# A change to a kernel

A Trainium2 kernel in raw Bass. Each change is traced through the code before it is run; then its result is given, and at the end why.

## The inputs

From the reference program:

~~~python
D_MODEL = 1024
BATCH = 1
SEQ = 256
DEPTH = 2
N_MIXERS = 2
N_ATTN_LAYERS = (DEPTH + 1) // 2
N_SGU_LAYERS = DEPTH // 2
N_HEADS = 16
N_KV_HEADS = 4
HEAD_DIM = 64
Q_PER_KV = N_HEADS // N_KV_HEADS
WINDOW = 128
BLOCK = 128
Q_DIM = N_HEADS * HEAD_DIM
KV_DIM = N_KV_HEADS * HEAD_DIM
QKV_DIM = Q_DIM + 2 * KV_DIM
ALIBI_MAX_BIAS = 8.0
CHUNK = 128
SGU_HALF = 3 * D_MODEL
N_SGU_GROUPS = 8
SGU_GROUP_DIM = SGU_HALF // N_SGU_GROUPS
D_FF = 2816
CONV_WIDTH = 3
EPS = 1e-6
DEPTH_2 = 1
D_SSM = D_MODEL
SSM_HEAD_DIM = 64
SSM_HEADS = D_SSM // SSM_HEAD_DIM
SSM_GROUPS = 2
SSM_STATE = 128
CONV_WIDTH_2 = 5
D_XBC = D_SSM + 2 * SSM_GROUPS * SSM_STATE
ATTN_HEAD_DIM = 64
ATTN_HEADS = D_MODEL // ATTN_HEAD_DIM
ATTN_KV_HEADS = 4
D_ATTN = ATTN_HEADS * ATTN_HEAD_DIM
D_KV = ATTN_KV_HEADS * ATTN_HEAD_DIM
D_MIX = D_SSM + D_ATTN
D_FF_2 = 4 * D_MODEL
IN_SIZES = (D_SSM, D_XBC, 2 * SSM_HEADS, D_ATTN, D_KV, D_KV)
D_IN = sum(IN_SIZES)
_drawn_inputs = setup_inputs
def setup_inputs(seed=0):
    out = dict(first_inputs(seed))
    for name, value in second_inputs(seed + 1).items():
        if name != "x":
            out[name + "_2"] = value
    return out
def setup_inputs(seed=0):
    import zlib
    import numpy as np
    out = dict(_drawn_inputs(seed))
    spreads = {}
    factors = {'sgu_ln_g': 3.365,
     'sgu_ln_b': 8.0,
     'ffn_conv_b': 3.192,
     'conv_b_2': 8.0,
     'd_skip_2': 5.5,
     'ssm_norm_2': 2.898,
     'attn_sink_2': 8.0,
     'norm_mlp_post_2': 3.059}
    for name, (base, spread) in spreads.items():
        noise = np.random.default_rng([zlib.crc32(name.encode()), seed]).standard_normal(out[name].shape)
        drawn = base * np.exp(spread * noise) if base else spread * noise
        out[name] = __import__('jax').numpy.asarray(drawn.astype(out[name].dtype))
    for name, factor in factors.items():
        out[name] = (out[name] * factor).astype(out[name].dtype)
    return out
~~~

## The kernel

This version passes the check below. Parts that the changes do not touch are left out, as marked.

~~~python
import math
from collections import namedtuple
import concourse.bass as bass
import numpy as np
from concourse import mybir
F32 = mybir.dt.float32
F32R = mybir.dt.float32r
ACT = mybir.ActivationFunctionType
ALU = mybir.AluOpType
AX = mybir.AxisListType
P = 128
SEQ = 256
TT = SEQ // P
D = 1024
# ... lines 15 to 17 left out
REP = HEADS // KV_HEADS
# ... lines 19 to 22 left out
HEAD_AT = [REP * (2 * (t // REP) + half) + t % REP for t in range(QT) for half in range(2)]
# ... lines 24 to 26 left out
SGT = SG // P
# ... lines 28 to 38 left out
N_SGV = N_FFN0 + 3 * FT
# ... lines 40 to 42 left out
N_MIX = N_FFN1 + 3 * FT
N_Z = N_MIX + XT + QT + KVT + 2
N_WO2 = N_Z + KT
N_MLP = N_WO2 + 2 * KT
UNITS = N_MLP + 2 * MT
# ... lines 48 to 54 left out
M_SINK1, M_SINK2, M_BV, M_DTB, M_ALOG, M_SKIP, M_BS, MISC = np.cumsum(
# ... lines 56 to 58 left out
FAR = 1e30
def build(nc, w, x_in, cols_in, misc_in, tables_in, rows_in, ws_in, wdt_in, out):
# ... lines 61 to 73 left out
    misc = sb("misc", [P, MISC])
# ... lines 75 to 79 left out
    st = sb("st", [P, 96])
    pad = sb("pad", [P, 2, SEQ + 4])
    arena = sb("arena", [P, 16640])
    ps = nc.alloc_psum_tensor("ps", [P, 8, 512], F32)
# ... lines 84 to 98 left out
    unit_used = sem("unit_used")
# ... lines 100 to 111 left out
    def lo_of(dve, n, i=0):
        s = n % RING
        dve.wait_ge(hi_done, n + 1 + RING * i)
        dve.tensor_tensor(w_lo[:, s, :], raw[:, s, :], w_hi[:, s, :].bitcast(F32),
                          ALU.subtract).then_inc(lo_done, 1)
    act_at, dve_at = [0], [0]
    def hi_to(act, n):
        while act_at[0] <= min(n, UNITS - 1):
            hi_of(act, act_at[0])
            act_at[0] += 1
# ... lines 122 to 156 left out
        for tt in tiles:
# ... lines 158 to 166 left out
    pre_sems = signals("pre", "sum mean root inv scaled turned hi lo")
    post_sems = signals("post", "tile0 term sum root inv added")
    next_sems = signals("next", "sum root inv turned hi lo row row_out")
    Norm = namedtuple("Norm", "n sum mean root inv scaled turned hi lo")
    Pre = namedtuple("Pre", "lo base")
    Update = namedtuple("Update", "n n_last tile0 term sum root inv added next")
    ROW = cut(16384, SEQ)
    EPS_COL = st[:, 90:91]
    def turn_pe(pe, q, base=4):
        for k in range(KT):
            if k % 4 == 0:
                pe.wait_ge(q.scaled, 2 * TT * q.n + TT * (k // 4 + 1))
            for tt in range(TT):
                mm = pe.transpose(turned(k, base)[:, tt * P:(tt + 1) * P], ybuf[:, tt, k * P:(k + 1) * P], ident)
            if k % 2:
                mm.then_inc(q.turned, 1)
# ... lines 183 to 186 left out
    def norm_squares(act, q, view, done, c0):
        for tt in range(TT):
# ... lines 189 to 191 left out
            act.activation(junk[:, :], view(tt), ACT.Square,
                           accum_out=st[:, c0 + tt:c0 + tt + 1]).then_inc(q.sum, 1)
    def norm_root(act, q, c0):
        act.wait_ge(q.mean, q.n + 1)
        act.activation(st[:, c0 + 4:c0 + 6], st[:, c0 + 2:c0 + 4], ACT.Sqrt).then_inc(q.root, 1)
# ... lines 197 to 199 left out
    def norm_mean(dve, q, c0):
        dve.wait_ge(q.sum, TT * (q.n + 1))
        dve.tensor_scalar(st[:, c0 + 2:c0 + 4], st[:, c0:c0 + 2], 1.0 / D, EPS,
                          ALU.mult, ALU.add).then_inc(q.mean, 1)
    def norm_inverse(dve, q, c0):
        dve.wait_ge(q.root, q.n + 1)
        dve.reciprocal(st[:, c0 + 6:c0 + 8], st[:, c0 + 4:c0 + 6]).then_inc(q.inv, 1)
        dve.wait_ge(q.inv, q.n + 1)
# ... lines 208 to 210 left out
    def scale_dve(dve, q, c0, src):
        for h in range(2):
            c = slice(h * D // 2, (h + 1) * D // 2)
            for tt in range(TT):
                dve.tensor_scalar(ybuf[:, tt, c], src[:, tt, c], st[:, c0 + 6 + tt:c0 + 7 + tt], None,
                                  ALU.mult).then_inc(q.scaled, 1)
    def turned(k, base=4):
# ... lines 218 to 220 left out
    def halves_act(act, q, g, base=4, tiles=range(KT)):
        for k in tiles:
            act.wait_ge(q.turned, KT // 2 * q.n + k // 2 + 1)
            act.activation(a_hi[:, k, :], turned(k, base), ACT.Copy, scale=gain(g, k)).then_inc(q.hi, 1)
    def halves_dve(dve, q, g, base=4):
        for k in range(KT):
            dve.wait_ge(q.hi, KT * q.n + k // 2 * 2 + 2)
            dve.scalar_tensor_tensor(a_lo[:, k, :], turned(k, base), gain(g, k),
                                     a_hi[:, k, :].bitcast(F32), ALU.mult,
                                     ALU.subtract).then_inc(q.lo, 1)
    def update(n, n_last):
        return Update(n, n_last, *post_sems, next_sems)
# ... lines 233 to 258 left out
    def turn_tile_pe(pe, u, tt):
        for k in range(KT):
            if k % 4 == 0:
                pe.wait_ge(u.added, 4 * u.n + 2 * tt + k // 4 + 1)
            pe.transpose(spun(tt, k), x[:, tt, k * P:(k + 1) * P], ident).then_inc(u.next.turned, 1)
    def row_pe(pe, u, bank):
        for tt in range(TT):
            pe.wait_ge(u.next.inv, TT * u.n + tt + 1)
            mm = pe.matmul(ps[:, bank, tile(tt)], st[:, 14 + tt:15 + tt].to_broadcast([P, P]), ident,
                           start=True, stop=True)
        mm.then_inc(u.next.row, 1)
    def row_dve(dve, rows, bank):
        dve.wait_ge(next_sems.row, rows)
        dve.tensor_copy(ROW, ps[:, bank, 0:SEQ]).then_inc(next_sems.row_out, 1)
        dve.wait_ge(next_sems.row_out, rows)
    def post_act(act, u, tt):
        acc_ready(act, u, tt)
        act.activation(junk[:, :], acc[tt], ACT.Square,
                       accum_out=st[:, tt:tt + 1]).then_inc(u.sum, 1)
        act.wait_ge(u.sum, TT * u.n + tt + 1)
        act.activation(st[:, 4 + tt:5 + tt], st[:, tt:tt + 1], ACT.Sqrt, bias=EPS_COL,
                       scale=1.0 / D).then_inc(u.root, 1)
    def next_act(act, u, tt):
        act.wait_ge(u.added, 4 * u.n + 2 * tt + 2)
        act.activation(junk[:, :], x[:, tt, :], ACT.Square,
                       accum_out=st[:, 8 + tt:9 + tt]).then_inc(u.next.sum, 1)
        act.wait_ge(u.next.sum, TT * u.n + tt + 1)
        act.activation(st[:, 12 + tt:13 + tt], st[:, 8 + tt:9 + tt], ACT.Sqrt, bias=EPS_COL,
                       scale=1.0 / D).then_inc(u.next.root, 1)
    def hi_tile_act(act, u, tt, g, tiles=range(KT)):
        for k in tiles:
            act.wait_ge(u.next.turned, KT * (TT * u.n + tt) + spun_with(tt, k))
            act.activation(a_hi[:, k, tile(tt)], spun(tt, k), ACT.Copy,
                           scale=gain(g, k)).then_inc(u.next.hi, 1)
    def lo_tile_dve(dve, u, tt, g):
        for k in range(KT):
            dve.wait_ge(u.next.hi, KT * (TT * u.n + tt) + spun_with(tt, k))
            dve.scalar_tensor_tensor(a_lo[:, k, tile(tt)], spun(tt, k), gain(g, k),
                                     a_hi[:, k, tile(tt)].bitcast(F32), ALU.mult,
                                     ALU.subtract).then_inc(u.next.lo, 1)
    def add_dve(dve, u, tt, r):
# ... lines 300 to 303 left out
        for h in range(2):
            dve.tensor_tensor(ybuf[:, tt, half(h)], acc[tt][:, half(h)], row[:, r % 2, half(h)],
                              ALU.mult).then_inc(u.term, 1)
            if h == 0:
                dve.wait_ge(u.root, TT * u.n + tt + 1)
                dve.reciprocal(st[:, 6 + tt:7 + tt], st[:, 4 + tt:5 + tt]).then_inc(u.inv, 1)
                dve.wait_ge(u.inv, TT * u.n + tt + 1)
            dve.wait_ge(u.term, 4 * u.n + 2 * tt + h + 1)
            dve.scalar_tensor_tensor(x[:, tt, half(h)], ybuf[:, tt, half(h)], st[:, 6 + tt:7 + tt],
                                     x[:, tt, half(h)], ALU.mult, ALU.add).then_inc(u.added, 1)
    def half(h):
        return slice(h * D // 2, (h + 1) * D // 2)
    def next_inverse(dve, u, tt):
        dve.wait_ge(u.next.root, TT * u.n + tt + 1)
        dve.reciprocal(st[:, 14 + tt:15 + tt], st[:, 12 + tt:13 + tt]).then_inc(u.next.inv, 1)
    def update_act(act, u, g, following, early):
        act.preload_act_table(ACT.Sqrt)
        post_act(act, u, 0)
        hi_tile_act(act, u, 0, g)
        post_act(act, u, 1)
        if early:
            hi_to(act, u.n_last + 3)
            hi_tile_act(act, u, 1, g)
            hi_to(act, u.n_last + 4)
            next_act(act, u, 0)
        else:
            next_act(act, u, 0)
            hi_tile_act(act, u, 1, g)
        next_act(act, u, 1)
        if following is not None:
            act.preload_act_table(following)
        hi_to(act, u.n_last + RING)
    def update_dve(dve, u, g, r, early, rows=None):
# ... lines 337 to 346 left out
        if rows is not None:
            row_dve(dve, rows, 1)
        lo_to(dve, u.n_last + RING)
    def last_update_act(act, u):
        act.preload_act_table(ACT.Sqrt)
        for tt in range(TT):
            post_act(act, u, tt)
    def last_update_dve(dve, u, r):
        for tt in range(TT):
# ... lines 356 to 373 left out
    def ffn_pe(pe, f, n0, u, following, turn_early=True):
        features(pe, n0, ps[:, 0, 0:SEQ], pre=after(u))
        row_pe(pe, u, 1)
# ... lines 377 to 379 left out
        pe.wait_ge(next_sems.row_out, f_row[f])
# ... lines 381 to 414 left out
    def ffn_pool(pool, f):
        pool.wait_ge(next_sems.row_out, f_row[f])
# ... lines 417 to 421 left out
    def ffn_dve_step(dve, f, n0, layer, t, i, split):
# ... lines 423 to 432 left out
        dve.tensor_scalar(F_CV[:, b, :], pad[:, b, 0:SEQ], col(0), col(3), ALU.mult,
                          ALU.add).then_inc(f.conv, 1)
        for k in (1, 2):
            dve.wait_ge(f.conv, 3 * t + k + 6 * i)
            dve.scalar_tensor_tensor(F_CV[:, b, :], pad[:, b, k:k + SEQ], col(k), F_CV[:, b, :],
                                     ALU.mult, ALU.add).then_inc(f.conv, 1)
# ... lines 439 to 445 left out
        dve.tensor_tensor(a_lo[:, f_slot(t), :], F_PR[:, b, :], a_hi[:, f_slot(t), :].bitcast(F32),
                          ALU.subtract).then_inc(f.lo, 1)
# ... lines 448 to 460 left out
    def ffn_act(act, f, n0):
        ffn_run(act, lambda t, i, s: ffn_act_step(act, f, n0, t, i, s), hi_of, hi_to, act_at, n0)
# ... lines 463 to 475 left out
    def qk1_dve(dve, j):
# ... lines 477 to 479 left out
        dve.tensor_scalar(dst, ps[:, qk_bank(j), 0:SEQ], cols[:, C_BQK + j:C_BQK + j + 1],
                          1.0 if is_k else DH ** -0.5, ALU.add, ALU.mult).then_inc(at1.qk, 1)
    def v1_dve(dve):
        dve.wait_ge(unit_used, N_QKV1 + QKT + 2)
        for tt in range(TT):
            dve.tensor_tensor(A_V[:, tt, :], ps[:, 6 + tt, 0:256], misc[:, M_BV:M_BV + 256],
                              ALU.add).then_inc(at1.v, 1)
# ... lines 487 to 494 left out
    def attn_sems(name):
        return signals(name, "qk v scores biased stat exp den norm0 norm1 turned copied out hi lo")
# ... lines 497 to 499 left out
    def attn_pe(pe, q, first):
# ... lines 501 to 513 left out
        def turn(h):
# ... lines 515 to 522 left out
            mm.then_inc(q.turned, 1)
# ... lines 524 to 540 left out
    def attn_act(act, q, first):
        seen, at, width = attn_plan(first)
        def exponentials(g, heads=range(REP)):
            if heads[0] == 0:
# ... lines 545 to 547 left out
                act.activation(stq[:, g % 2, 3, :], stq[:, g % 2, 2, :], ACT.Exp).then_inc(q.exp, 1)
            for r in heads:
                for b in range(TT):
                    s = A_S[:, g % 3, r, at[b]:at[b] + P * len(seen[b])]
                    k = b * REP + r
                    act.activation(s, s, ACT.Exp, bias=stq[:, g % 2, 1, k:k + 1],
                                   accum_out=stq[:, g % 2, 4, k:k + 1]).then_inc(q.exp, 1)
        def copy(h):
            act.wait_ge(q.turned, h + 1)
# ... lines 557 to 564 left out
    def attn_normalise(eng, q, first, g, b, done):
        seen, at, width = attn_plan(first)
        s = A_S[:, g % 3, :, at[b]:at[b] + P * len(seen[b])]
        inv = stq[:, g % 2, 6, b * REP:(b + 1) * REP].rearrange("p (r a) -> p r a", a=1)
        eng.wait_ge(q.den, 2 * g + 2)
        eng.tensor_tensor(s, s, inv.to_broadcast([P, REP, P * len(seen[b])]), ALU.mult).then_inc(done, 1)
# ... lines 571 to 573 left out
    def attn_dve(dve, q, first, m_sink):
        seen, at, width = attn_plan(first)
        dist = tab[:, T_D1:T_D1 + width] if first else tab[:, T_D2:T_D2 + width]
        def maxima(g):
            if g >= 3:
                dve.wait_ge(q.turned, REP * (g - 2))
            if g >= 2:
                dve.wait_ge(q.exp, 9 * (g - 1))
            stat = lambda k: stq[:, g % 2, k, :]
            for r in range(REP):
                h = REP * g + r
                dve.wait_ge(q.scores, h + 1)
                dve.scalar_tensor_tensor(A_S[:, g % 3, r, 0:width], dist, -SLOPE[h],
                                         ps[:, r, 0:width], ALU.mult, ALU.add).then_inc(q.biased, 1)
# ... lines 588 to 593 left out
            sink = misc[:, m_sink + REP * g:m_sink + REP * (g + 1)]
            both = sink.rearrange("p (a r) -> p a r", a=1).to_broadcast([P, TT, REP])
            two = lambda k: stat(k).rearrange("p (b r) -> p b r", b=TT)
            dve.tensor_tensor(two(0), two(0), both, ALU.max).then_inc(q.stat, 1)
            dve.wait_ge(q.stat, 5 * g + 3)
            dve.tensor_scalar(stat(1), stat(0), -1.0, None, ALU.mult).then_inc(q.stat, 1)
            dve.tensor_tensor(two(2), both, two(0), ALU.subtract).then_inc(q.stat, 1)
        def divide(g):
            stat = lambda k: stq[:, g % 2, k, :]
            dve.wait_ge(q.exp, 9 * (g + 1))
            dve.tensor_tensor(stat(5), stat(4), stat(3), ALU.add).then_inc(q.den, 1)
# ... lines 605 to 608 left out
            dve.reciprocal(stat(6), stat(5)).then_inc(q.den, 1)
            attn_normalise(dve, q, first, g, 0, q.norm0)
        def low(g):
            dve.wait_ge(q.hi, g + 1)
            t = KT + 2 * g
            dve.tensor_tensor(a_lo[:, t:t + 2, :].rearrange("p a b -> p (a b)"), ps[:, 6 + g % 2, :],
                              a_hi[:, t:t + 2, :].rearrange("p a b -> p (a b)").bitcast(F32),
                              ALU.subtract).then_inc(q.lo, 1)
# ... lines 617 to 626 left out
    def bias1_dve(dve):
        dve.wait_ge(bias_hi, 2)
        dve.tensor_tensor(B_LO, row[:, 0, :], B_HI.bitcast(F32), ALU.subtract).then_inc(bias_lo, 1)
# ... lines 630 to 636 left out
    def attn1_pe(pe):
# ... lines 638 to 665 left out
        held_pe(pe, updates[0], [(N_WO1 + k, KT + k) for k in range(KT - HELD, KT)],
                lambda slot: pe.wait_ge(at1.lo, (slot - KT) // 2 + 1), False, True)
    def attn1_act(act):
        at = attn_act(act, at1, True)
        hi_to(act, N_QKV1 + 10)
        at.exponentials(0)
        hi_to(act, N_QKV1 + 13)
        at.exponentials(1)
        hi_to(act, N_WO1 + RING - 1)
# ... lines 675 to 737 left out
    def sgu_pe(pe, u):
# ... lines 739 to 749 left out
        row_pe(pe, u, 6)
# ... lines 751 to 764 left out
        pe.wait_ge(next_sems.row_out, 2)
# ... lines 766 to 786 left out
        held_pe(pe, updates[2], [(N_SGO + j, s_slot(j)) for j in range(SGT - HELD, SGT)], held_ready, False, True)
    def s_slot(j):
        return KT + (j % 3 if j < SGT - 1 else 3)
    def sgu_act(act):
        hi_to(act, N_SGV + 5)
        for c in range(SGC):
# ... lines 793 to 796 left out
            hi_to(act, N_SGV + 4 * c + 8)
            for tt in range(TT):
                act.wait_ge(unit_used, N_SGV + 4 * c + 4)
                if c == 0:
                    act.wait_ge(next_sems.inv, TT * updates[1].n + tt + 1)
                act.activation(G_V[:, tt, c * 512:(c + 1) * 512], ps[:, VB[c % 3][tt], :],
                               ACT.Gelu_apprx_tanh, scale=st[:, 14 + tt:15 + tt],
                               accum_out=lns[:, L_SUM + 6 * tt + c:L_SUM + 6 * tt + c + 1]).then_inc(g_sem.v, 1)
            hi_to(act, N_SGV + 4 * c + 9)
# ... lines 806 to 834 left out
        def straight_pair(p):
            pair(p, 0, lambda j: hi_to(act, N_SGU + 2 * p + 6 + j))
# ... lines 837 to 862 left out
        for j in range(19, SGT):
# ... lines 864 to 867 left out
            hi_to(act, min(N_SGO + j + 5, N_FFN1 + 1))
    def sgu_dve(dve):
# ... lines 870 to 875 left out
        row_dve(dve, 2, 6)
        lo_to(dve, N_SGV + 4 * SGC - 1 + 6)
        dve.wait_ge(g_sem.v, 2 * SGC)
        dve.tensor_reduce(lns[:, L_TOT:L_TOT + 2], lns[:, L_SUM:L_SUM + 12].rearrange("p (a b) -> p a b", a=2),
                          AX.X, ALU.add).then_inc(g_sem.stat, 1)
# ... lines 881 to 887 left out
        dve.wait_ge(g_sem.square, 12)
        dve.tensor_reduce(lns[:, L_VSUM:L_VSUM + 2], lns[:, L_SQ:L_SQ + 12].rearrange("p (a b) -> p a b", a=2),
                          AX.X, ALU.add).then_inc(g_sem.stat, 1)
        dve.wait_ge(g_sem.stat, 3)
        dve.tensor_scalar(lns[:, L_VAR:L_VAR + 2], lns[:, L_VSUM:L_VSUM + 2], 1.0 / SG, EPS,
                          ALU.mult, ALU.add).then_inc(g_sem.stat, 1)
        dve.wait_ge(g_sem.root, 1)
        dve.reciprocal(lns[:, L_INV:L_INV + 2], lns[:, L_ROOT:L_ROOT + 2]).then_inc(g_sem.stat, 1)
        dve.wait_ge(g_sem.stat, 5)
        dve.tensor_tensor(lns[:, L_SHIFT:L_SHIFT + 2], lns[:, L_INV:L_INV + 2], lns[:, L_NEG:L_NEG + 2],
                          ALU.mult).then_inc(g_sem.stat, 1)
        pair_row(2)
        lo_to(dve, N_SGU + 11)
        def gate(j, i=0):
            b = j % 3
            c = C_LN + 2 * j
            g = cols[:, c:c + 1] if isinstance(i, int) else cols[:, bass.ds(c + 12 * i, 1)]
            u = G_U[:, j, :] if isinstance(i, int) else \
                G_U[:, bass.ds(j + 6 * i, 1), :].rearrange("p a t -> p (a t)")
            dve.wait_ge(g_sem.mixed, j + 1 + 6 * i)
            dve.wait_ge(g_sem.affine, 2 * j + 2 + 12 * i)
            if j >= 3:
                dve.wait_ge(g_sem.lo, j - 2 + 6 * i)
            dve.scalar_tensor_tensor(G_PR[:, b, :].rearrange("p (c t) -> p c t", c=TT),
                                     ps[:, 4 + b, 0:SEQ].rearrange("p (c t) -> p c t", c=TT), g,
                                     G_AFF[:, b:b + 1, :].to_broadcast([P, TT, P]), ALU.mult,
                                     ALU.add).then_inc(g_sem.gated, 1)
            dve.wait_ge(g_sem.gated, j + 1 + 6 * i)
            dve.tensor_tensor(G_PR[:, b, :], G_PR[:, b, :], u, ALU.mult).then_inc(g_sem.product, 1)
        def low(j, i=0):
            dve.wait_ge(g_sem.hi, j + 1 + 6 * i)
            dve.tensor_tensor(a_lo[:, s_slot(j), :], G_PR[:, j % 3, :],
                              a_hi[:, s_slot(j), :].bitcast(F32), ALU.subtract).then_inc(g_sem.lo, 1)
        with dve.Fori(0, SGT // 6 - 2) as i:
            for p in range(3, 6):
                pair_row(p, i)
                for k in range(2):
                    lo_of(dve, N_SGU + 2 * p + 6 + k, i)
        dve_at[0] = N_SGO
        pair_row(9)
        gate(0)
        gate(1)
        lo_to(dve, N_SGO + 1)
        low(0)
        pair_row(10)
        gate(2)
        lo_to(dve, N_SGO + 3)
        pair_row(11)
        lo_to(dve, N_SGO + 5)
        low(1)
        with dve.Fori(0, 3) as i:
            for j in range(1, 7):
                gate(j + 2, i)
                lo_of(dve, N_SGO + j + 5, i)
                low(j + 1, i)
        dve_at[0] = N_SGO + 24
        for j in range(19, SGT):
            if j + 2 < SGT:
                gate(j + 2)
            lo_to(dve, min(N_SGO + j + 5, N_FFN1 + 1))
            if j + 1 < SGT:
                low(j + 1)
    def sgu_pool(pool):
        def affine(j):
            b, c, g = j % 3, C_LN + 2 * j + 1, j // 3
            if j >= 3:
                pool.wait_ge(g_sem.gated, j - 2)
            pool.tensor_tensor(G_AFF[:, b, :], G_R[:, g, :], cols[:, c:c + 1].to_broadcast([P, P]),
                               ALU.mult).then_inc(g_sem.affine, 1)
            pool.wait_ge(g_sem.affine, 2 * j + 1)
            pool.tensor_tensor(G_AFF[:, b, :], G_AFF[:, b, :], misc[:, M_BS + g * P:M_BS + (g + 1) * P],
                               ALU.add).then_inc(g_sem.affine, 1)
# ... lines 960 to 966 stand in the diff
    S_CV, S_SL = cut(12288, 2, SEQ), cut(12800, 2, SEQ)
    S_Z = cut(12288, TT, D)
    x_sem = signals("xbc", "copied conv silu turned moved")
    def xbc_dst(j):
        return S_SL[:, j % 2, :] if j < 8 else S_F[:, j - 8, :]
    def x_unit(j):
        return N_MIX + 2 + (2 * j if j < QKT else j + QKT)
    def x_bank(j):
        return 4 + j % 2
    V_BANKS = (0, 3)
    def mixer_in_pe(pe, u, q):
        def turn(j):
            pe.wait_ge(x_sem.silu, j + 1)
            if j >= 2:
                pe.wait_ge(x_sem.moved, j - 1)
            for tt in range(TT):
                mm = pe.transpose(ps[:, 6 + j % 2, tt * P:(tt + 1) * P],
                                  xbc_dst(j)[:, tt * P:(tt + 1) * P], ident)
            mm.then_inc(x_sem.turned, 1)
        def v(tt, pre):
            for h in range(2):
                tokens(pe, N_MIX + h, [ps[:, b, 0:256] for b in V_BANKS], 4 * h, 4, 256, pre=pre, tiles=(tt,))
# ... lines 989 to 1001 stand in the diff
                dt_sums_pe(pe)
            if j < QKT:
                if j == 0:
                    pe.wait_ge(next_sems.row_out, 4)
                elif j == 1:
                    pe.wait_ge(q.v, TT)
# ... lines 1008 to 1015 stand in the diff
            dst = S_X[:, :, j * P:(j + 1) * P] if j < 8 else S_B[:, :, (j - 8) * P:(j - 7) * P]
# ... lines 1017 to 1044 stand in the diff
            dve.tensor_tensor(pad[:, b, 2:2 + SEQ], ps[:, x_bank(j), 0:SEQ], ROW, ALU.mult).then_inc(x_sem.copied, 1)
            dve.wait_ge(x_sem.copied, j + 1)
            if j >= 2:
                dve.wait_ge(x_sem.silu, j - 1)
            dve.tensor_scalar(S_CV[:, b, :], pad[:, b, 0:SEQ], cols[:, c:c + 1], cols[:, c + 5:c + 6],
                              ALU.mult, ALU.add).then_inc(x_sem.conv, 1)
            for k in range(1, 5):
# ... lines 1052 to 1060 stand in the diff
                dve.scalar_tensor_tensor(dst, ps[:, 2 + j % 2, 0:SEQ], DH ** -0.5 if j < QT else 1.0, ROW,
                                         ALU.mult, ALU.mult).then_inc(q.qk, 1)
    dts = sb("dts", [P, 12, 64])
    ex = sb("ex", [P, 4, HEADS])
    ea = sb("ea", [P, 32])
    d_sem = signals("dt", "w_hi w_lo product moved turned step exp ln sums decay")
    V_A, V_NEG, V_E, V_U, V_L, V_D, V_EQ, V_D2, V_RD, V_T, V_DT, V_DA = range(12)
    DT_T = cut(2048, SEQ)
    def dt_pe(pe):
        pe.wait_ge(d_sem.w_lo, 1)
        for k in range(KT):
            mm = three(pe, ps[0:32, 1, 0:SEQ], wdt_hi[:, k, :], wdt_lo[:, k, :], a_hi[:, k, :], a_lo[:, k, :],
                       k == 0, k == KT - 1)
        mm.then_inc(d_sem.product, 1)
    def dt_turn_pe(pe):
        pe.wait_ge(d_sem.moved, 1)
        for tt in range(TT):
            mm = pe.transpose(ps[:, 1, SEQ + 32 * tt:SEQ + 32 * (tt + 1)], DT_T[0:32, tt * P:(tt + 1) * P],
                              ident[0:32, 0:32])
        mm.then_inc(d_sem.turned, 1)
    def dt_move_act(act):
        act.wait_ge(d_sem.product, 1)
        act.activation(DT_T[0:32, :], ps[0:32, 1, 0:SEQ], ACT.Copy).then_inc(d_sem.moved, 1)
    def dt_sums_pe(pe):
        pe.wait_ge(d_sem.step, 13)
        da = dts[:, V_DA, :].rearrange("p (a b) -> p a b", a=TT)
        for n, (m, c, d) in enumerate(((gt, 0, 0), (lt, 1, 1), (ge, 0, 1), (le, 1, 0))):
            mm = pe.matmul(ps[:, 1, 128 + 16 * n:144 + 16 * n], m, da[:, c, 16 * d:16 * d + 16],
                           start=True, stop=True)
        mm.then_inc(d_sem.sums, 1)
    def dt_act(act):
# ... lines 1092 to 1097 stand in the diff
        act.wait_ge(d_sem.sums, 1)
        act.activation(ex[:, :, :].rearrange("p a b -> p (a b)"), ps[:, 1, 128:192], ACT.Exp).then_inc(d_sem.decay, 1)
    def dt_dve(dve):
        v = lambda k: dts[:, k, :]
        two = lambda k: v(k).rearrange("p (a b) -> p a b", a=TT)
        row32 = lambda t, o: t[:, o:o + 32].rearrange("p (a b) -> p a b", a=1).to_broadcast([P, TT, 32])
        step = [0]
        def then(ins):
# ... lines 1106 to 1128 stand in the diff
        return v.rearrange("p (h a) -> p h a", a=1).to_broadcast([P, n, width])
    def eight(v):
        return v.rearrange("p (h e) -> p h e", h=8)
    def y_of(n):
        return ybuf[:, n % 2, (n // 2) * 512:(n // 2 + 1) * 512]
    def x_of(n):
        return S_X[:, n % 2, (n // 2) * 512:(n // 2 + 1) * 512]
    def ssd_pool(pool):
        pool.wait_ge(d_sem.step, 13)
        for b in range(16):
            k, q, d = b // 4, b // 2 % 2, b % 2
            g, c = k // 2, k % 2
            if b >= 2:
                pool.wait_ge(s_sem.diff, b - 1)
            o = 32 * c + 16 * d + 8 * g + 4 * q
            mask = (gt, lt)[d].rearrange("p (a b) -> p a b", a=1).to_broadcast([P, 4, P])
            pool.tensor_tensor(S_LA[:, b % 2, :].rearrange("p (h t) -> p h t", h=4), mask,
                               heads_bc(dts[:, V_DA, o:o + 4], 4, P), ALU.mult).then_inc(s_sem.la, 1)
            if b % 2 and 3 <= b <= 9:
                n = (b - 3) // 2
                pool.wait_ge(x_sem.moved, XT - 2)
                pool.tensor_tensor(eight(y_of(n)), eight(x_of(n)),
                                   heads_bc(misc[:, M_SKIP + 8 * (n // 2):M_SKIP + 8 * (n // 2) + 8], 8, DH),
                                   ALU.mult).then_inc(s_sem.skipped, 1)
    def ssd_pe(pe):
        def diff(b):
            pe.wait_ge(s_sem.la, b + 1)
            if b >= 2:
                pe.wait_ge(s_sem.exp, b - 1)
            for h in range(4):
                mm = pe.matmul(ps[:, 4 + b % 2, h * P:(h + 1) * P], S_LA[:, b % 2, h * P:(h + 1) * P],
                               (le, ge)[b % 2], start=True, stop=True)
            mm.then_inc(s_sem.diff, 1)
        def products(k):
            g, c = k // 2, k % 2
            t = slice(c * P, (c + 1) * P)
            if k >= 1:
                pe.wait_ge(s_sem.cb_out, 2 * k)
            pe.matmul(ps[:, 6, 0:P], S_F[:, g, t], S_F[:, 2 + g, t], start=True,
                      stop=True).then_inc(s_sem.cb, 1)
        def diagonal(j):
            k, q = j // 2, j % 2
            c = k % 2
            pe.wait_ge(s_sem.pair, j + 1)
            if k >= 2:
                pe.wait_ge(s_sem.t, c + 1)
            for h in range(4):
                o = (4 * q + h) * DH
                mm = pe.matmul(ps[:, c, o:o + DH], S_E[:, 2 * (j % 2), h * P:(h + 1) * P],
                               x_of(k)[:, o:o + DH], start=True, stop=True)
            mm.then_inc(s_sem.y, 1)
        def state(k):
            g, c = k // 2, k % 2
            pe.wait_ge(s_sem.xdd, k + 1)
            if k >= 1:
                pe.wait_ge(s_sem.state_out, k)
            pe.matmul(ps[:, 7, :], S_B[:, c, g * P:(g + 1) * P], S_XDD, start=True,
                      stop=True).then_inc(s_sem.state, 1)
        def off(k):
            g, c = k // 2, k % 2
            pe.wait_ge(s_sem.state_out, k + 1)
            if g:
                pe.wait_ge(s_sem.scaled, 2 - c)
            pe.matmul(ps[:, 2 + (1 - c), :], S_F[:, 2 + g, (1 - c) * P:(2 - c) * P], S_ST[:, c, :],
                      start=True, stop=True).then_inc(s_sem.off, 1)
        pe.wait_ge(x_sem.moved, XT - 2)
        pe.wait_ge(x_sem.copied, XT)
        pe.wait_ge(at2.qk, QKT)
        for k in range(4):
            products(k)
            diff(4 * k)
            diff(4 * k + 1)
            state(k)
# ... lines 1202 to 1208 left out
    def ssd_act(act):
        act.wait_ge(x_sem.silu, XT)
        for k in range(4):
            g = k // 2
            for b in range(4 * k, 4 * k + 4):
# ... lines 1214 to 1216 left out
                act.activation(S_E[:, b % 4, :], ps[:, 4 + b % 2, :], ACT.Exp).then_inc(s_sem.exp, 1)
# ... lines 1218 to 1232 left out
    def ssd_dve(dve):
        def outputs(g):
            for n in (2 * g, 2 * g + 1):
                dve.wait_ge(s_sem.y, 2 * n + 2)
                dve.wait_ge(s_sem.scaled, n + 1)
                dve.tensor_tensor(S_T[:, n % 2, :], S_T[:, n % 2, :], ps[:, n % 2, :], ALU.add).then_inc(s_sem.t, 1)
            for n in (2 * g, 2 * g + 1):
                dve.wait_ge(s_sem.t, n + 1)
                dve.wait_ge(s_sem.skipped, n + 1)
                dve.tensor_tensor(y_of(n), y_of(n), S_T[:, n % 2, :], ALU.add).then_inc(s_sem.comb, 1)
        dve.wait_ge(d_sem.decay, 1)
        for k in range(4):
# ... lines 1245 to 1248 left out
            dve.tensor_tensor(decayed[:, k % 2, :], dts[:, V_DT, o:o + 8], ex[:, c, 8 * g:8 * g + 8],
# ... lines 1250 to 1261 left out
            for q in range(2):
                for d in range(2):
                    b = 4 * k + 2 * q + d
                    dve.wait_ge(s_sem.exp, b + 1)
                    for h in range(4):
                        e = S_E[:, b % 4, h * P:(h + 1) * P]
                        t = 32 * c + 16 * d + 8 * g + 4 * q + h
                        ins = dve.scalar_tensor_tensor(e, e, dts[:, V_DT, t:t + 1], S_CB[:, k % 2, d, :],
# ... lines 1270 to 1272 left out
                dve.tensor_tensor(S_E[:, 2 * q, :], S_E[:, 2 * q, :], S_E[:, 2 * q + 1, :],
                                  ALU.add).then_inc(s_sem.pair, 1)
# ... lines 1275 to 1280 left out
    def z_act(act, c):
        for tt in range(TT):
            act.wait_ge(unit_used, N_Z + 4 * c + 4)
            act.activation(S_Z[:, tt, c * 512:(c + 1) * 512], ps[:, 4 + 2 * c + tt, :],
                           ACT.Silu, scale=st[:, 14 + tt:15 + tt]).then_inc(z_sem.silu, 1)
    def z_dve(dve):
        dve.wait_ge(z_sem.silu, 4)
        for tt in range(TT):
# ... lines 1289 to 1295 left out
    def attn2_pe(pe):
        at = attn_pe(pe, at2, False)
        pe.wait_ge(s_sem.exp, 16)
# ... lines 1299 to 1332 left out
        held_pe(pe, updates[4], [(N_WO2 + k, k) for k in range(2 * KT - HELD, 2 * KT)], lambda slot: None, False, True)
    def attn2_act(act):
        at = attn_act(act, at2, False)
        hi_to(act, N_Z + 7)
# ... lines 1337 to 1353 left out
        hi_to(act, N_WO2 + 1)
# ... lines 1355 to 1363 left out
        hi_to(act, N_WO2 + 4)
        at.high(2)
        for h in range(HEADS - REP, HEADS):
            at.copy(h)
            hi_to(act, N_WO2 + h - (HEADS - REP) + 5)
# ... lines 1369 to 1401 left out
    def mlp_pe(pe, u, following):
# ... lines 1403 to 1410 left out
        row_pe(pe, u, 1)
        up(1)
        up(2)
        pe.wait_ge(next_sems.row_out, 5)
# ... lines 1415 to 1424 left out
    def mlp_act(act):
# ... lines 1426 to 1432 left out
        mlp_steps(act, step, hi_of, hi_to, act_at)
    def mlp_dve(dve):
        def step(t, i, split):
# ... lines 1436 to 1442 left out
            dve.tensor_tensor(a_lo[:, m_slot(t), :], M_PR[:, t % 3, :], a_hi[:, m_slot(t), :].bitcast(F32),
                              ALU.subtract).then_inc(m_sem.lo, 1)
# ... lines 1445 to 1458 left out
    updates = [update(n, begins - 1) for n, begins in enumerate((N_FFN0, N_SGV, N_FFN1, N_MIX, N_MLP, UNITS))]
# ... lines 1460 to 1463 left out
    with nc.Block() as block:
        @block.sync
        def _(sp):
            for tt in range(TT):
                sp.dma_start(x[:, tt, :], x_rows[:, tt, :]).then_inc(x_loaded[tt], 16)
            for s in range(RING):
                sp.dma_start(raw[:, s, :], w[s]).then_inc(raw_loaded[s], 16)
            with sp.Fori(0, UNITS // RING - 1) as i:
                for s in range(RING):
                    sp.wait_ge(lo_done, s + 1 + RING * i)
                    sp.dma_start(raw[:, s, :], w[bass.ds(i * RING + RING + s, 1)].rearrange("a p n -> p (a n)")
                                 ).then_inc(raw_loaded[s], 16)
            for n in range(2 * TT):
                sp.wait_ge(post_sems.added, 4 * 5 + n + 1)
                sp.dma_start(out_rows[:, n // 2, half(n % 2)], x[:, n // 2, half(n % 2)]).then_inc(out_done, 16)
            sp.wait_ge(out_done, 16 * 2 * TT)
        @block.gpsimd
        def _(pool):
            def load_row(r):
                pool.dma_start(row[:, r % 2, :], rows_in[r:r + 1, :].to_broadcast([P, D])).then_inc(row_loaded[r % 2], 16)
            def updated(u):
                pool.wait_ge(post_sems.added, 4 * (u + 1))
            pool.memset(pad[:], 0.0).then_inc(pad_ready, 1)
            pool.memset(EPS_COL, EPS).then_inc(pad_ready, 1)
            attn_pool(pool, at1, True, range(2))
            load_row(0)
            for view, src in ((wdt[:], wdt_in), (tab[:, P:T_D1], tables_in[:, P:T_D1]),
                              (tab[:, T_D2:], tables_in[:, T_D2:]),
                              (misc[:, M_BS:], misc_in[:, M_BS:].to_broadcast([P, MISC - M_BS]))):
                pool.dma_start(view, src).then_inc(late_loaded, 16)
            load_row(1)
            pool.dma_start(G_WS, ws_in).then_inc(ws_loaded, 16)
            attn_pool(pool, at1, True, range(2, KV_HEADS))
            pool.wait_ge(late_loaded, 64)
            pool.wait_ge(ws_loaded, 16)
            pool.tensor_tensor(G_WS, G_WS, le.rearrange("p (a b) -> p a b", a=1).to_broadcast([P, GROUPS, P]),
                               ALU.mult).then_inc(g_sem.masked, 1)
            pool.wait_ge(bias_lo, 1)
            load_row(2)
            updated(0)
            load_row(3)
            ffn_pool(pool, ffn[0])
            updated(1)
            load_row(4)
            sgu_pool(pool)
            updated(2)
            load_row(5)
            ffn_pool(pool, ffn[1])
            updated(3)
            load_row(6)
            ssd_pool(pool)
            attn_pool(pool, at2, False)
            updated(4)
        @block.scalar
        def _(act):
            act.dma_start(ident, tables_in[:, T_ID:T_ID + P]).then_inc(ident_loaded, 16)
            act.dma_start(cols[:], cols_in).then_inc(cols_loaded, 16)
            act.preload_act_table(ACT.Sqrt)
            norm_act(act, first, lambda tt: x[:, tt, :], lambda tt: (x_loaded[tt], 16), 8)
            hi_to(act, 1)
            act.wait_ge(cols_loaded, 16)
            halves_act(act, first, 0)
            act.dma_start(tab[:, T_D1:T_D2], tables_in[:, T_D1:T_D2]).then_inc(early_loaded, 16)
            act.dma_start(misc[:, 0:M_BS], misc_in[:, 0:M_BS].to_broadcast([P, M_BS])).then_inc(early_loaded, 16)
            hi_to(act, 5)
            attn1_act(act)
            act.wait_ge(late_loaded, 64)
            act.activation(wdt_hi[:], wdt[:], ACT.Copy).then_inc(d_sem.w_hi, 1)
            hi_to(act, N_FFN0 + 1)
            act.wait_ge(pad_ready, 2)
            update_act(act, updates[0], 1, ACT.Gelu_apprx_tanh, False)
            ffn_act(act, ffn[0], N_FFN0)
            update_act(act, updates[1], 2, ACT.Gelu_apprx_tanh, True)
# ... lines 1537 to 1543 stand in the diff
            attn2_act(act)
            hi_to(act, N_MLP + 1)
            update_act(act, updates[4], 5, None, False)
            mlp_act(act)
            last_update_act(act, updates[5])
        @block.vector
        def _(dve):
            norm_dve(dve, first, 8)
            scale_dve(dve, first, 8, x)
            lo_to(dve, 1)
            dve.wait_ge(cols_loaded, 16)
            halves_dve(dve, first, 0)
            attn1_dve(dve)
            dve.wait_ge(d_sem.w_hi, 1)
            dve.tensor_tensor(wdt_lo[:], wdt[:], wdt_hi[:].bitcast(F32), ALU.subtract).then_inc(d_sem.w_lo, 1)
            lo_to(dve, N_FFN0 + 1)
            update_dve(dve, updates[0], 1, 1, False, 1)
            dve.wait_ge(pad_ready, 2)
            ffn_dve(dve, ffn[0], N_FFN0, 0)
            update_dve(dve, updates[1], 2, 2, True)
            sgu_dve(dve)
            update_dve(dve, updates[2], 3, 3, False, 3)
            ffn_dve(dve, ffn[1], N_FFN1, 1)
            update_dve(dve, updates[3], 4, 4, False)
            mixer_in_dve(dve, at2, updates[3])
            lo_to(dve, N_Z + 5)
            ssd_dve(dve)
            attn2_dve(dve)
            lo_to(dve, N_MLP + 1)
            update_dve(dve, updates[4], 5, 5, False, 5)
            mlp_dve(dve)
            last_update_dve(dve, updates[5], 6)
        @block.tensor
        def _(pe):
            keep_warm(pe, WARM_FIRST, 7, ident_loaded, 16)
            for tt in range(TT):
                keep_warm(pe, WARM_FIRST, 7, first.sum, tt + 1)
            turn_pe(pe, first)
            attn1_pe(pe)
            def settle(u, *tiles):
                keep_warm(pe, WARM, 0, u.sum, TT * u.n + 2)
                keep_warm(pe, WARM, 0, u.inv, TT * u.n + 2)
                for tt in tiles:
                    turn_tile_pe(pe, u, tt)
            settle(updates[0], 1)
            ffn_pe(pe, ffn[0], N_FFN0, updates[0], updates[1])
            sgu_pe(pe, updates[1])
            settle(updates[2], 1)
            ffn_pe(pe, ffn[1], N_FFN1, updates[2], updates[3])
            mixer_in_pe(pe, updates[3], at2)
            ssd_pe(pe)
            attn2_pe(pe)
            settle(updates[4], 1)
            mlp_pe(pe, updates[4], updates[5])
def head_order():
    return np.concatenate([np.arange(h * DH, (h + 1) * DH) for h in HEAD_AT])
def as_features(m):
    k, n = m.shape
    return m.reshape(KT, P, n // P, P).transpose(2, 1, 0, 3).reshape(n // P, P, KT * P)
def as_tokens(m, width):
    k, n = m.shape
    nk = UNIT // width
    v = m.reshape(KT // nk, nk, P, n // width, width).transpose(3, 0, 2, 1, 4)
    return v.reshape(-1, P, UNIT)
def as_rows(m):
    return m.reshape(-1, P, D)
def interleave(groups):
    return np.stack(groups, 1).reshape(-1, P, UNIT)
def lagged(ins, outs):
    n = len(outs)
    return np.concatenate([interleave([a[:2] for a in ins]), interleave([*(a[2:n - 2] for a in ins), outs[:n - 4]]),
                           interleave([a[n - 2:] for a in ins]), outs[n - 4:]])
def ffn_units(w_in, w_out):
# ... lines 1617 to 1621 left out
def tables():
# ... lines 1623 to 1625 left out
    before = np.where(f > p, p + P - f, FAR)
# ... lines 1627 to 1630 left out
    return np.concatenate([*masks, own, before, own, *near], 1).astype(np.float32)
def kernel(**inputs):
# ... lines 1633 to 1639 left out
    build(nc, *(aps[n] for n in ("w", "x", "cols", "misc", "tables", "rows", "ws", "wdt")), out)
    r = run_bass_kernel_spmd(nc, [{"in_" + n: a for n, a in arrays.items()}], core_ids=[0])
    return r.results[0]["out"].reshape(1, SEQ, D)
def layouts(v):
# ... lines 1644 to 1669 left out
    ln = np.stack([v["sgu_ln_g"][0], v["sgu_ln_b"][0]]).reshape(2, SGT, P).transpose(2, 1, 0).reshape(P, -1)
    bqk = np.concatenate([tiles(bq[:D][order]), tiles(bq[D:D + 256])], 1)[:, QK_ORDER]
    cols = np.concatenate([*(tiles(g) for g in gains), bqk, conv, xc, ln], 1)
    misc = np.concatenate([v["attn_sinks"][0][HEAD_AT], v["attn_sink_2"][0][HEAD_AT], bq[D + 256:], v["dt_bias_2"].ravel(),
# ... lines 1674 to 1678 left out
    arrays = dict(w=w, x=v["x"][0], cols=cols, misc=misc, tables=tables(), rows=rows, ws=ws, wdt=wdt)
    return {k: np.ascontiguousarray(a) for k, a in arrays.items()}
~~~

## The check

Each version is built for the chip and then run in the instruction-level simulator with its race detector on. The run must end, and the outputs must be finite and agree with the reference within bounds. A version can fail by a data race, a semaphore race, a deadlock, NaN or inf, wrong values, a read of memory that it has not written, or a refusal by the build. The simulator fills memory that was never written with NaN and refuses most reads of bytes that still belong to an earlier tile. The race detector takes semaphore waits and drains, with what follows from them, as order. Queue order serves between TensorE's matmuls and transposes, except in the row-tile case below; on another engine it does not order a compute instruction's write after an earlier compute instruction's read, whatever the distance. It also counts as data races, when nothing orders them, two engines on one PSUM bank and 32-partition quadrant, reads included; two matmuls from different row tiles of one tiling mode into one bank and quadrant; and two Pool instructions in which different Q7 cores both read or both write the same 16 partitions, the cores being counted from each operand's start partition. A wait on an engine's compute instruction covers its earlier compute instructions. Most reads of SBUF or PSUM bytes last written under another tensor's name are refused, padding included.

## Change 1, to the kernel above

~~~diff
--- before.py
+++ after.py
@@ -960,7 +960,7 @@
         pool.wait_ge(g_sem.rows_out, 1)
         for j in range(SGT):
             affine(j)
-    DT_STEP, DT_SUMS = 2, 4
+    DT_SUMS = 8
     S_X, S_B, S_F = cut(6144, TT, D), cut(8192, TT, 256), cut(8704, 4, SEQ)
     S_T, S_XDD, S_ST = cut(9728, 2, 512), cut(10752, 512), cut(11264, 2, 512)
     S_E, S_LA, S_CB = cut(12288, 4, 512), cut(14336, 2, 512), cut(15360, 2, 2, P)
@@ -989,13 +989,14 @@
         v(0, Pre(u.next.lo, 2 * KT * u.n))
         turn_tile_pe(pe, u, 1)
         v(1, after(u))
-        row_pe(pe, u, 2)
+        dt_pe(pe)
         for j in range(XT):
             if j >= 2:
                 pe.wait_ge(x_sem.copied, j - 1)
             features(pe, x_unit(j), ps[:, x_bank(j), 0:SEQ])
             if j == 0:
-                dt_pe(pe)
+                row_pe(pe, u, 2)
+                dt_turn_pe(pe)
             if 1 <= j < XT - 1:
                 turn(j - 1)
             if j == DT_SUMS:
@@ -1008,8 +1009,6 @@
                 else:
                     pe.wait_ge(q.qk, j - 1)
                 features(pe, x_unit(j) + 1, ps[:, 2 + j % 2, 0:SEQ])
-            if j == 0:
-                dt_turn_pe(pe)
     def mixer_in_act(act):
         def move(j):
             act.wait_ge(x_sem.turned, j + 1)
@@ -1017,28 +1016,31 @@
             act.activation(dst, ps[:, 6 + j % 2, 0:SEQ].rearrange("p (a b) -> p a b", a=TT),
                            ACT.Copy).then_inc(x_sem.moved, 1)
         for j in range(XT):
-            hi_to(act, x_unit(j) + 5)
             if j == 0:
                 dt_move_act(act)
+            hi_to(act, x_unit(j) + 5)
             if 2 <= j < XT:
                 move(j - 2)
             hi_to(act, x_unit(j) + 6)
-            if j == DT_STEP:
+            if j == 0:
                 dt_act(act)
-            if j == DT_SUMS + 1:
-                decay_act(act)
+                act.preload_act_table(ACT.Silu)
             act.wait_ge(x_sem.conv, 5 * j + 5)
             if 2 <= j < 8:
                 act.wait_ge(x_sem.turned, j - 1)
             act.activation(xbc_dst(j), S_CV[:, j % 2, :], ACT.Silu).then_inc(x_sem.silu, 1)
+        decay_act(act)
     def mixer_in_dve(dve, q, u):
-        row_dve(dve, 4, 2)
         for tt in range(TT):
             dve.wait_ge(unit_used, N_MIX + 2)
             dve.tensor_scalar(A_V[:, tt, :], ps[:, V_BANKS[tt], 0:256], st[:, 14 + tt:15 + tt], None,
                               ALU.mult).then_inc(q.v, 1)
+        dt_before, dt_between, dt_behind = dt_dve(dve)
         for j in range(XT):
             lo_to(dve, x_unit(j) + 5)
+            if j == 0:
+                row_dve(dve, 4, 2)
+                dt_before()
             c = C_XBC + 6 * j
             b = j % 2
             dve.wait_ge(unit_used, x_unit(j) + 1)
@@ -1052,9 +1054,11 @@
                 dve.wait_ge(x_sem.conv, 5 * j + k)
                 dve.scalar_tensor_tensor(S_CV[:, b, :], pad[:, b, k:k + SEQ], cols[:, c + k:c + k + 1],
                                          S_CV[:, b, :], ALU.mult, ALU.add).then_inc(x_sem.conv, 1)
+            if j == 0:
+                dt_between()
+            if j == 1:
+                dt_behind()
             lo_to(dve, x_unit(j) + 6)
-            if j == DT_STEP:
-                dt_dve(dve)
             if j < QKT:
                 dve.wait_ge(unit_used, x_unit(j) + 2)
                 dst = A_Q[:, j, :] if j < QT else A_K[:, j - QT, :]
@@ -1092,6 +1096,7 @@
         act.wait_ge(d_sem.step, 3)
         act.activation(dts[:, V_E, :], dts[:, V_NEG, :], ACT.Exp).then_inc(d_sem.exp, 1)
         act.activation(ea[:, :], misc[:, M_ALOG:M_ALOG + 32], ACT.Exp).then_inc(d_sem.exp, 1)
+        act.preload_act_table(ACT.Ln)
         act.wait_ge(d_sem.step, 4)
         act.activation(dts[:, V_L, :], dts[:, V_U, :], ACT.Ln).then_inc(d_sem.ln, 1)
     def decay_act(act):
@@ -1106,23 +1111,27 @@
             ins.then_inc(d_sem.step, 1)
             step[0] += 1
             dve.wait_ge(d_sem.step, step[0])
-        dve.wait_ge(d_sem.turned, 1)
-        for tt in range(TT):
-            then(dve.scalar_tensor_tensor(two(V_A)[:, tt, :], ps[:, 1, SEQ + 32 * tt:SEQ + 32 * (tt + 1)],
-                                          st[:, 14 + tt:15 + tt], misc[:, M_DTB:M_DTB + 32], ALU.mult, ALU.add))
-        then(dve.scalar_tensor_tensor(v(V_NEG), v(V_A), -1.0, v(V_A), ALU.mult, ALU.min))
-        dve.wait_ge(d_sem.exp, 2)
-        then(dve.tensor_scalar(v(V_U), v(V_E), 1.0, None, ALU.add))
-        then(dve.tensor_scalar(v(V_D), v(V_U), 1.0, None, ALU.subtract))
-        then(dve.tensor_scalar(v(V_EQ), v(V_U), 1.0, None, ALU.is_equal))
-        then(dve.tensor_tensor(v(V_D2), v(V_D), v(V_EQ), ALU.add))
-        then(dve.reciprocal(v(V_RD), v(V_D2)))
-        then(dve.tensor_tensor(v(V_T), v(V_E), v(V_RD), ALU.mult))
-        dve.wait_ge(d_sem.ln, 1)
-        then(dve.tensor_tensor(v(V_D), v(V_L), v(V_EQ), ALU.add))
-        then(dve.tensor_tensor(v(V_T), v(V_T), v(V_D), ALU.mult))
-        then(dve.scalar_tensor_tensor(v(V_DT), v(V_A), 0.0, v(V_T), ALU.max, ALU.add))
-        then(dve.scalar_tensor_tensor(two(V_DA), two(V_DT), -1.0, row32(ea, 0), ALU.mult, ALU.mult))
+        def before():
+            dve.wait_ge(d_sem.turned, 1)
+            for tt in range(TT):
+                then(dve.scalar_tensor_tensor(two(V_A)[:, tt, :], ps[:, 1, SEQ + 32 * tt:SEQ + 32 * (tt + 1)],
+                                              st[:, 14 + tt:15 + tt], misc[:, M_DTB:M_DTB + 32], ALU.mult, ALU.add))
+            then(dve.scalar_tensor_tensor(v(V_NEG), v(V_A), -1.0, v(V_A), ALU.mult, ALU.min))
+        def between():
+            dve.wait_ge(d_sem.exp, 2)
+            then(dve.tensor_scalar(v(V_U), v(V_E), 1.0, None, ALU.add))
+            then(dve.tensor_scalar(v(V_D), v(V_U), 1.0, None, ALU.subtract))
+            then(dve.tensor_scalar(v(V_EQ), v(V_U), 1.0, None, ALU.is_equal))
+            then(dve.tensor_tensor(v(V_D2), v(V_D), v(V_EQ), ALU.add))
+            then(dve.reciprocal(v(V_RD), v(V_D2)))
+            then(dve.tensor_tensor(v(V_T), v(V_E), v(V_RD), ALU.mult))
+        def behind():
+            dve.wait_ge(d_sem.ln, 1)
+            then(dve.tensor_tensor(v(V_D), v(V_L), v(V_EQ), ALU.add))
+            then(dve.tensor_tensor(v(V_T), v(V_T), v(V_D), ALU.mult))
+            then(dve.scalar_tensor_tensor(v(V_DT), v(V_A), 0.0, v(V_T), ALU.max, ALU.add))
+            then(dve.scalar_tensor_tensor(two(V_DA), two(V_DT), -1.0, row32(ea, 0), ALU.mult, ALU.mult))
+        return before, between, behind
     s_sem = signals("ssd", "la diff exp m pair cb cb_out decayed xdd state state_out off scaled skipped t y comb")
     decayed = sb("decayed", [P, 2, 8])
     def heads_bc(v, n, width):
@@ -1537,7 +1546,7 @@
             sgu_act(act)
             update_act(act, updates[2], 3, ACT.Gelu_apprx_tanh, False)
             ffn_act(act, ffn[1], N_FFN1)
-            update_act(act, updates[3], 4, ACT.Silu, False)
+            update_act(act, updates[3], 4, ACT.Exp, False)
             mixer_in_act(act)
             hi_to(act, N_Z + 5)
             ssd_act(act)
~~~

### Trace

1. The diff, in order.
 - Constants: `DT_STEP` goes, `DT_SUMS` moves from 4 to 8.
 - PE: `dt_pe` (bank 1) now stands before the j loop. `row_pe` (bank 2) and `dt_turn_pe` (bank 1) stand in j=0 after the bank-4 features.
 - ACT: `dt_move_act` precedes `hi_to` at j=0, `dt_act` is at j=0, `decay_act` follows the loop, and preloads are added.
 - DVE: `row_dve(dve, 4, 2)` moves from the top, before the `A_V` scaling, to j=0 after `lo_to`. `dt_dve` becomes three closures, at j=0 before the copy, j=0 after the taps, and j=1 after the taps.
 - The update preloads `Exp` instead of `Silu`.

2. Step counts. `before` makes 2 + 1 = 3 steps, `between` 6 (total 9), `behind` 4 (total 13). `dt_act` waits for 3 before Exp and 4 before Ln, and the fourth step is the V_U write. `dt_sums_pe` and `ssd_pool` wait for 13, so all constants agree.

3. Is there a cycle at j=0? PE runs `dt_pe`, features(N_MIX+2), `row_pe`, `dt_turn_pe`. ACT runs `dt_move_act` on `d_sem.product`, which needs nothing later from ACT: `update_act` ended with `hi_to(act, u.n_last + RING)`. ACT then converts through N_MIX+7 and N_MIX+8 before `dt_act`, while PE's first features do not wait for `dt_act`. DVE does `lo_to` N_MIX+7, `row_dve`, then `before` on `turned`, which gives ACT step 3. `between` waits for exp 2, which ACT issues after step 3 alone, and step 4 then frees Ln. ACT next waits for conv 5, which DVE issued before `between`. DVE's `lo_to(N_MIX+8)` has its `hi_done` already. Nothing waits in a circle.

4. j=1 and later. DVE's `lo_to(N_MIX+9)` needs ACT past silu 0, which Ln and conv 5 permit. `behind` waits for ln 1, issued in ACT's j=0. PE `turn(0)` waits for silu 1. At j=8, PE waits for step 13, met in DVE's j=1. `decay_act` waits for `sums` after j=11, and PE issues the sums at j=8 without needing decay. The loop ends. `hi_of` is left out, so its slot waits are not counted here.

5. Can the early `dt_pe` collide in bank 1? It follows `v(1, after(u))`, whose wait is on the update's `next.lo`, behind the DVE adds that consumed the accumulators. ACT reads bank 1 after `product`; `dt_turn_pe` writes after `moved`; DVE reads after `turned`; `dt_sums_pe` writes after step 13; ACT reads after `sums`. During the longer gap before decay, qk features use banks 2 and 3, x features 4 and 5, and turns 6 and 7. The next bank-1 writer is `diagonal`, held by `s_sem.pair`, which DVE raises only after `dve.wait_ge(d_sem.decay, 1)`. Bank 1 is ordered.

6. Is bank 2 or ROW disturbed? PE still has `pe.wait_ge(next_sems.row_out, 4)` before the j=0 qk features into bank 2. The first ROW read is the pad product, after `row_dve`'s own wait for `row_out` 4. Both are closed by those waits.

7. DT_T (arena 2048 to 2303) is written by ACT after `product` and read by PE before the later j features. Any `A_K` write comes at j=8 or 9 behind `unit_used`, which PE raises after the transposes. V_A, V_NEG and V_E are each written before their reads, by `then`'s waits and `d_sem.exp`. `V_D` is rewritten in `behind` after steps that were waited for. No never-written read appears.

8. Now the waits that left with the `row_dve` block. Before the change, DVE first ran `dve.wait_ge(next_sems.row, rows)`. PE raised that count in `row_pe` after `pe.wait_ge(u.next.inv, TT * u.n + tt + 1)` for both tiles, so it also ordered DVE after its own reciprocals into `st[:, 14:16]`. After the change, `A_V` runs first: `dve.wait_ge(unit_used, N_MIX + 2)`, then a `tensor_scalar` whose pointer scalar is `st[:, 14 + tt:15 + tt]`. The writer is `dve.reciprocal(st[:, 14 + tt:15 + tt], ...)` in `next_inverse`, the same engine, with only `next.inv` marking completion.

9. Does `unit_used` N_MIX+2 bring that order? PE raises it in `v`, ahead of `row_pe`. The printed PE waits before it are `next.lo` through `Pre(u.next.lo, ...)` and `after(u)`, plus `added` in `turn_tile_pe`; the weight units' waits lie in the unprinted `tokens`. None is `next.inv`. For tile 0 a later `lo_tile_dve` could cover the reciprocal. For tile 1, `update_act` with early False runs `hi_tile_act(act, u, 1, g)` and only then `next_act(act, u, 1)`, so the root of tile 1 comes after all of tile 1's hi halves. The matching DVE order would be lo tile 1, then `next_inverse` of tile 1, which `next.lo` does not cover. `update_dve`'s body is left out.

10. Could `lo_done` cover it? PE needs units N_MIX and N_MIX+1. If these were split in the final `lo_to(dve, u.n_last + RING)`, after the reciprocal, PE's wait would carry the order. The printed neighbours go the other way: `lo_to(dve, N_FFN0 + 1)`, `lo_to(dve, N_MLP + 1)` and the cap `N_FFN1 + 1` all reach begin+1 before the update. The tail of `ffn_dve` is left out. `hi_done`, which `lo_of` waits for, comes from ACT and follows `root`, not `inv`.

11. Does queue order serve instead? The Trainium skill's VectorE page says DRAIN does not make a same-engine read-after-write safe, with a per-partition scalar operand as its measured stale case. An intervening op removed staleness there, but the detector counts waits and drains. The kernel itself follows every such write with a wait, as `then` and `norm_inverse` do. No printed wait closes the `st[:, 15:16]` pair.

12. Weighing: deadlock, banks, step counts and arena reuse all close. The lost transitive wait on `next.inv` leaves the `A_V` scaling of tile 1 reading DVE's fresh reciprocal unordered. The two unprinted orders could rescue it. The forecast is a data race on `st`, met at `mixer_in_dve`'s first loop.

Verdict before the run: it fails with a data race (chance of passing: 27 in 100).

### Result

The version failed with a data race.

~~~text
RaceCondition: Single-core race (core 0)
READ(st) without proper synchronization with prior op WRITE(st) which is DVE instruction #775, but this READ is only synchronized with DVE instructions through #774.
Prior Instruction I-3451 : DVE Reciprocal wait:S[next_root]>=8 out=[dt.float32@st_set+15:[[96, 128], [1, 1]]] in=[dt.float32@st_set+13:[[96, 128], [1, 1]]]  update:S[next_inv]++1
Current Instruction I-3463 : DVE TensorScalarPtr wait:S[unit_used]>=226 out=[dt.float32@arena_set+5888:[[16640, 128], [1, 256]]] in=[dt.float32@ps_set+1536:[[4096, 128], [1, 256]], dt.float32@st_set+15:[[96, 128], [1, 1]]] op0=AluOpType.mult reverse0=False op1=AluOpType.bypass reverse1=False apply_transpose=False is_tensor_scalar_addr=False is_scalar_tensor_tensor=False is_tensor_tensor_scan=False negate_second_output=False  update:S[attn2_v]++1
~~~

## Trying a fix

Step 8 found it: `dve.reciprocal` (I-3451, DVE #775, `next_root`>=8) writes `st` column 15; the `A_V` scaling of tile 1 (I-3463) reads it behind only `unit_used`>=226. The repair tried here supplies `next_inv`>=8, previously carried by `row_dve`, before this first read.

~~~diff
--- before.py
+++ after.py
@@ -1032,4 +1032,5 @@
         decay_act(act)
     def mixer_in_dve(dve, q, u):
+        dve.wait_ge(u.next.inv, TT * (u.n + 1))
         for tt in range(TT):
             dve.wait_ge(unit_used, N_MIX + 2)
~~~

With `u.n` 3 the wait is for 8, the count that the reciprocal of tile 1 raises, so both pointer scalars are ordered. The two increments come from earlier DVE instructions, so no cycle arises, and no later one comes before the next update. `before` reads `st` behind `turned`, after `row_pe`. A second fault hidden in the moved bank 1 or arena work, or in left-out lines, is the remaining risk; a pass is likely. Chance of passing: 86 in 100.

The patched version passed the check.

The pass confirms that the wait for `next_inv` 8 closes the race and that no second fault was hidden behind it, in the simulator; the patched version was not run on a chip. The patch cures the fault and keeps the whole change. It gives up only that the tile 0 scaling may start before the reciprocal of tile 1 has completed. No other printed place shows the same slip: `sgu_act` waits for `next_sems.inv` itself.

## Why change 1 failed

The rule is the check's: waits and drains, with what follows from them, order one VectorE instruction's read after another's write; queue order does not. Before the change, `dve.wait_ge(next_sems.row, rows)` protected the `A_V` loop, because `row_pe` raises `row` only after waiting for `next.inv` of both tiles.

On a chip, likely only the checker objects: tile 0's `tensor_scalar` always runs between the two, and the Trainium skill's VectorE page measured stale scalars between consecutive operations, gone with one operation between. That is a measurement, not a guarantee; not run.

The trace in hindsight. The forecast was right. Steps 8 and 9 decided it: the lost transitive wait on `next.inv`, and tile 1's reciprocal lying behind everything that `next.lo` covers.

Step 11 is false in "follows every such write with a wait": `next_inverse` ends at `.then_inc(u.next.inv, 1)` with no wait after it.

Steps 9 and 10 rested on left-out lines (`update_dve`, `tokens`, the tail of `ffn_dve`); step 7's placing of `A_K` was a guess. "Only synchronized with DVE instructions through #774" settles that neither `next.lo` nor the weight splits reach the reciprocal. The patched version's pass agrees with steps 3 to 6 on deadlock and banks, for the simulator.

To carry over. When a block with a wait is moved later on VectorE, list what that wait covered through other engines, and check each operation now ahead of it, per-partition scalar operands written by the same engine included.
